# A change to a kernel

A Trainium2 kernel in Tile. Each change is traced through the code before it is run; then its result is given, and at the end why.

## The inputs

From the reference program:

~~~python
D_MODEL = 1024
BATCH = 1
SEQ = 1024
DEPTH = 2
GRID_W = 64
CTX_LEN = 256
N_MIXERS = 4
Q_BLOCK = 128
ROPE_THETA = 10000.0
NORM_EPS = 1e-6
CONV_WIDTH = 31
CONV_PAD = CONV_WIDTH // 2
GQA_HEADS = 16
GQA_KV_HEADS = 4
GQA_GROUP = GQA_HEADS // GQA_KV_HEADS
GQA_HEAD_DIM = D_MODEL // GQA_HEADS
POOL_WINDOWS = (2, 4, 8, 16)
POOL_GROUP = D_MODEL // len(POOL_WINDOWS)
MLA_HEADS = 16
MLA_NOPE = 64
MLA_ROPE = 32
MLA_V = 64
MLA_QK = MLA_NOPE + MLA_ROPE
MLA_Q_LORA = 768
MLA_KV_LORA = 256
D_FF = 4 * D_MODEL
N_CONV = (DEPTH + 3) // N_MIXERS
N_GQA = (DEPTH + 2) // N_MIXERS
N_POOL = (DEPTH + 1) // N_MIXERS
N_MLA = DEPTH // N_MIXERS
kernel_name = 'hybrid_interleaved_dit_ctx_prefix'
~~~

The reference program's inputs, by name, type and shape:

~~~text
x: float32 [1, 1024, 1024]
c: float32 [1, 1024]
ctx: float32 [1, 256, 1024]
c_ctx: float32 [1024]
norm1_g: float32 [2, 1024]
norm2_g: float32 [2, 1024]
w_mod: float32 [2, 1024, 6144]
b_mod: float32 [2, 6144]
w_ff1: float32 [2, 1024, 4096]
w_ff2: float32 [2, 4096, 1024]
conv_w_pw1: float32 [1, 1024, 2048]
conv_w_dw: float32 [1, 31, 1024]
conv_b_dw: float32 [1, 1024]
conv_ln_g: float32 [1, 1024]
conv_ln_b: float32 [1, 1024]
conv_w_pw2: float32 [1, 1024, 1024]
gqa_w_qkv: float32 [1, 1024, 1536]
gqa_q_norm: float32 [1, 64]
gqa_k_norm: float32 [1, 64]
gqa_w_o: float32 [1, 1024, 1024]
pool_w: float32 [0, 4, 256, 256]
pool_scale: float32 [0, 1024]
mla_w_dq: float32 [0, 1024, 768]
mla_q_lora_norm: float32 [0, 768]
mla_w_uq: float32 [0, 768, 1536]
mla_w_dkv: float32 [0, 1024, 288]
mla_kv_lora_norm: float32 [0, 256]
mla_w_ukv: float32 [0, 256, 2048]
mla_q_norm: float32 [0, 96]
mla_k_norm: float32 [0, 96]
mla_w_o: float32 [0, 1024, 1024]
~~~

## The kernel

This version passes the check below. Parts that the changes do not touch are left out, as marked.

~~~python
import math
from contextlib import ExitStack
import numpy as np
import concourse.bass as bass
import concourse.tile as tile
from concourse import mybir
from concourse.masks import make_identity
F32 = mybir.dt.float32
F32R = mybir.dt.float32r
BF16 = mybir.dt.bfloat16
AF = mybir.ActivationFunctionType
ALU = mybir.AluOpType
AX = mybir.AxisListType
PSUM = bass.MemoryType.PSUM
DRAM = bass.MemoryType.DRAM
P = 128
D = 1024
KT = D // P
SEQ = 1024
CTX = 256
TOK = SEQ + CTX
NF = 32
TAPS = 31
HALO = TAPS
HEADS = 16
KVH = 4
GRP = HEADS // KVH
HD = 64
EPS = 1e-6
PW = [[(0, 432)], [(432, 608), (1024, 1280)], [(608, 1024)]]
OB = [[(0, 416)], [(416, 592), (1024, 1280)], [(592, 1024)]]
BW = 432
UW = 494
UPOS = [[31], [31, 222], [31]]
CVN = [432, 464, 432]
CVP = [[(16, 0, 416)], [(0, 0, 176), (207, 176, 256)], [(0, 0, 432)]]
def size(blk):
    return sum(e - s for s, e in blk)
def segs_of(blk):
    out, a = [], 0
    for s, e in blk:
        out.append((a, e - s, int(s >= SEQ)))
        a += e - s
    return out
VEC = {}
_off = 0
for _n, _w in [("n1", 16), ("n2", 16), ("bmod", 96), ("bdw", 8), ("lng", 8), ("lnb", 8), ("taps", 8 * TAPS)]:
    VEC[_n] = (_off, _w)
    _off += _w
NVEC = _off
class Kern:
    def __init__(self, ctx, tc, A, out):
        self.ctx, self.tc, self.nc, self.A, self.out = ctx, tc, tc.nc, A, out
        self.bg = []
        self.credit = 0.0
    def pump(self, budget):
        self.credit = min(self.credit + budget, 8.0)
        while self.credit > 0 and self.bg:
            for g in list(self.bg):
                try:
                    v = next(g)
                except StopIteration:
                    self.bg.remove(g)
                    break
                if v is not None:
                    self.credit -= v
                    break
            else:
                return
    def drain(self, g):
        while g in self.bg:
            self.pump(8.0)
    def run(self, g):
        for _ in g:
            pass
    def unit(self, src, ring=None):
        nc = self.nc
        pool, rb, wb = ring or self.ring
        with self.tc.high_priority(self.ahead):
            raw = pool.tile([P, 1024], F32, tag="raw", name="raw", bufs=rb)
            nc.sync.dma_start(out=raw, in_=src)
            w = pool.tile([P, 2, 1024], F32R, tag="wsp", name="wsp", bufs=wb)
            nc.scalar.activation(w[:, 0], raw, AF.Copy)
            nc.gpsimd.tensor_tensor(w[:, 1], raw, w[:, 0].bitcast(F32), ALU.subtract)
        return w
    def kunit(self, src, ring=None):
        return self.unit(src, ring).rearrange("p s (k m) -> p s k m", k=KT)
    def mm3(self, ps, pairs, first=True, last=True):
        n = len(pairs)
        mm = self.nc.tensor.matmul
        for i, ((wh, wl), (ah, al)) in enumerate(pairs):
            mm(ps, lhsT=wh, rhs=ah, start=first and i == 0, stop=False)
            mm(ps, lhsT=wl, rhs=ah, start=False, stop=False)
            mm(ps, lhsT=wh, rhs=al, start=False, stop=last and i == n - 1)
    def kpairs(self, w, a, N):
        return [((w[:, 0, k], w[:, 1, k]), (a[:, 0, k, :N], a[:, 1, k, :N])) for k in range(KT)]
    def small_rstd(self, v, tag):
        nc = self.nc
        sh = list(v.shape)
        w = sh[0]
        s = self.small.tile([P] + sh[1:], F32, tag=tag + "s", name="rs_s")[:w]
        y = self.small.tile([P] + sh[1:], F32, tag=tag + "y", name="rs_y")[:w]
        nc.scalar.activation(s, v, AF.Sqrt)
        nc.vector.reciprocal(y, s)
        nc.vector.tensor_tensor(s, v, y, ALU.mult)
        nc.vector.scalar_tensor_tensor(s, s, -0.5, y, ALU.mult, ALU.mult)
        nc.vector.scalar_tensor_tensor(y, s, 1.5, y, ALU.add, ALU.mult)
        return y
    def rstd_spread(self, acc, N):
        nc = self.nc
        w = -(-N // 4)
        assert 4 * w == N
        st = self.ps_st.tile([P, 4], F32, tag="st", name="st")
# ... lines 114 to 116 left out
        v = self.small.tile([P, 4], F32, tag="v4", name="v4")[:w]
        nc.vector.tensor_scalar(v, st[:w], 1.0 / D, EPS, ALU.mult, ALU.add)
        r = self.small_rstd(v, "r4")
        dg = self.tmp.tile([P, 512], F32, tag="tmp", name="dg")
# ... lines 121 to 123 left out
        rb = self.ps_rb.tile([P, 512], F32, tag="rb", name="rb")
        nc.tensor.matmul(rb[:, :N], lhsT=self.ones[:w, :], rhs=dg[:w, :N], start=True, stop=True)
        return rb
    def sumsq(self, get, N, box):
        nc = self.nc
        acc = [self.tmp.tile([P, 512], F32, tag="acc", name="acc%d" % i, bufs=3) for i in range(2)]
        for k in range(KT):
# ... lines 131 to 133 left out
            else:
                sq = self.tmp.tile([P, 512], F32, tag="tmp", name="sq")
# ... lines 136 to 141 left out
    def modnorm(self, get, N, segs, G, S, dst, inplace=False, dve_lo=(), wait=None):
# ... lines 143 to 145 left out
        rb = self.rstd_spread(box[0], N)
# ... lines 147 to 153 left out
        for k in range(KT):
            t = self.tmp.tile([P, 512], F32, tag="tmp", name="t")
            src = t[:, :N]
            if inplace:
                src = get(k)
            else:
                nc.vector.tensor_tensor(t[:, :N], rb[:, :N], get(k), ALU.mult)
            for a, n, c in segs:
                nc.vector.tensor_scalar(t[:, a:a + n], src[:, a:a + n], G[c][:, k:k + 1], S[c][:, k:k + 1],
                                        ALU.mult, ALU.add)
            nc.scalar.activation(dst[:, 0, k, :N], t[:, :N], AF.Copy)
            (nc.vector if k in dve_lo else nc.gpsimd).tensor_tensor(
                dst[:, 1, k, :N], t[:, :N], dst[:, 0, k, :N].bitcast(F32), ALU.subtract)
            yield 0.4 if inplace else 0.9
    def col(self, m, j):
        return m[:, j * 8:j * 8 + 8]
    def mod_done(self, i, j, dst, src=None):
        nc = self.nc
        o = VEC["bmod"][0] + i * 48 + j * 8
        d = self.col(dst, j)
        nc.vector.tensor_tensor(d, d if src is None else src, self.vec[:, o:o + 8], ALU.add)
        if j in (1, 4):
            g = VEC["n1" if j == 1 else "n2"][0] + i * 8
            nc.vector.scalar_tensor_tensor(d, d, 1.0, self.vec[:, g:g + 8], ALU.add, ALU.mult)
    def mods(self, i, chunks, cond, dst):
        nc = self.nc
        sc = self.cp.tile([P, D], F32, tag="sc", name="sc")
        nc.sync.dma_start(out=sc, in_=self.A[cond].broadcast_to([P, D]))
        nc.scalar.activation(sc, sc, AF.Silu)
        for j in chunks:
            for u in range(8):
                pool, rb, _ = self.ring
                raw = pool.tile([P, 1024], F32, tag="raw", name="rawm", bufs=rb)
                nc.sync.dma_start(out=raw, in_=self.A["wmod"][i, j * 8 + u])
                scr = self.small.tile([P, 1024], BF16, tag="scr", name="scr", bufs=1)
                nc.vector.tensor_tensor_reduce(scr, raw, sc, 1.0, 0.0, ALU.mult, ALU.add,
                                               accum_out=dst[:, j * 8 + u:j * 8 + u + 1])
                yield 1.2
            self.mod_done(i, j, dst)
            yield 0.2
    def first_mods(self):
        nc = self.nc
        cc = self.cp.tile([P, KT, 2], F32, tag="cc", name="cc")
        nc.sync.dma_start(out=cc, in_=self.A["ccol"])
        nc.scalar.activation(cc, cc, AF.Silu)
        rows = [self.ps_mm.tile([P, 512], F32, tag="mm", name="row") for _ in range(4)]
        pool, rb, _ = self.ring
        for kk in range(4):
            for c in range(4):
                raw = pool.tile([P, 2, 512], F32, tag="raw", name="rawm", bufs=rb)
                nc.sync.dma_start(out=raw, in_=self.A["wmod0"][c, kk].rearrange("p (k n) -> p k n", k=2))
                for z in range(2):
                    k = 2 * kk + z
                    nc.tensor.matmul(rows[c][0:2, :], lhsT=cc[:, k], rhs=raw[:, z], start=k == 0, stop=k == KT - 1)
        yield
        tp = self.ps_st.tile([P, 16, 2], F32, tag="st", name="tpm")
        for c in range(4):
            r = self.tmp.tile([P, 512], F32, tag="tmp", name="mrow")
            if c % 2:
                nc.vector.tensor_copy(r[0:2], rows[c][0:2])
            else:
                nc.scalar.activation(r[0:2], rows[c][0:2], AF.Copy)
            for z in range(4):
                nc.tensor.transpose(tp[:, 4 * c + z], r[0:2, z * P:(z + 1) * P], self.ident[0:2, 0:2])
        for q, dst in enumerate((self.m0, self.c0)):
            for j in range(2):
                self.mod_done(0, j, dst, tp[:, 8 * j:8 * j + 8, q])
    def mlp(self, i, X, h, N, segs, gates, budget, hook=None, done=None, ring2=None):
        nc = self.nc
        CH = 4
        for c in range(NF // CH):
            hT = []
            for f in range(c * CH, c * CH + CH):
                w = self.kunit(self.A["w1"][i, f])
                ps = self.ps_mm.tile([P, 512], F32, tag="mm", name="ps")
                self.mm3(ps[:, :N], self.kpairs(w, h, N))
                r = self.tmp.tile([P, 512], F32, tag="tmp", name="r")
                s = self.tmp.tile([P, 512], F32, tag="tmp", name="s")
                ht = self.hp.tile([P, 2, self.hw], F32R, tag="ht", name="ht")
                nc.scalar.activation(r[:, :N], ps[:, :N], AF.Relu)
                nc.scalar.activation(ht[:, 0, :N], r[:, :N], AF.Square)
                nc.scalar.activation(s[:, :N], r[:, :N], AF.Square)
                nc.vector.tensor_tensor(ht[:, 1, :N], s[:, :N], ht[:, 0, :N].bitcast(F32), ALU.subtract)
                hT.append(ht)
                self.pump(budget)
            ws = [self.unit(self.A["w2"][i, f], ring2) for f in range(c * CH, c * CH + CH)]
            for m2 in range(0, KT, 2):
                pss = [self.ps_mm.tile([P, 512], F32, tag="mm", name="ps") for _ in range(2)]
                for part in (range(0, CH - 1), range(CH - 1, CH)):
                    for z in range(2):
                        ms = slice((m2 + z) * P, (m2 + z + 1) * P)
                        self.mm3(pss[z][:, :N], [((ws[q][:, 0, ms], ws[q][:, 1, ms]),
                                                  (hT[q][:, 0, :N], hT[q][:, 1, :N])) for q in part],
                                 first=part[0] == 0, last=part[-1] == CH - 1)
                for z in range(2):
                    m = m2 + z
                    for a, n, cc in segs:
                        nc.vector.scalar_tensor_tensor(X[:, m, a:a + n], pss[z][:, a:a + n], gates[cc][:, m:m + 1],
                                                       X[:, m, a:a + n], ALU.mult, ALU.add)
                    if done and c == NF // CH - 1:
                        done(m)
                    self.pump(budget * 0.4)
            if hook:
                hook(c)
    def xu(self, name, width=BW):
        return self.xp.tile([P, KT * UW], F32, tag="xu", name=name)[:, :KT * width].rearrange("p (k n) -> p k n", k=KT)
    def load_x(self, name, blk, parts=1):
        x = self.xu(name)
        st = KT // parts
        for q in range(parts):
            ks = slice(q * st, (q + 1) * st)
            a = 0
            for s, e in blk:
                self.nc.sync.dma_start(out=x[:, ks, a:a + e - s], in_=self.A["x"][:, ks, s:e])
                a += e - s
        return x
    def norm1_block(self, b, **kw):
        x = self.load_x("xn", PW[b], 4 if b == 0 else 1)
        h = self.hl.tile([P, 2, KT, BW], F32R, tag="hl", name="h1")
        self.h1[b] = h
        N = size(PW[b])
        yield from self.modnorm(lambda k: x[:, k, :N], N, segs_of(PW[b]),
                                [self.col(self.m0, 1), self.col(self.c0, 1)],
                                [self.col(self.m0, 0), self.col(self.c0, 0)], h, inplace=True, **kw)
    def pw1(self, b, budget, after=None):
        nc = self.nc
        N = size(PW[b])
        h = self.h1[b]
        u = self.xu("u", UW)
        self.u[b] = u
        self.udone[b] = 0
        if b == 0:
            nc.gpsimd.memset(u[:, :, 0:HALO], 0.0)
        else:
            n0 = PW[b - 1][0][1] - PW[b - 1][0][0]
            nc.vector.tensor_copy(u[:, :, 0:HALO], self.u[b - 1][:, :, n0:n0 + HALO])
        if b == 1:
            nc.gpsimd.memset(u[:, :, 207:222], 0.0)
            nc.gpsimd.memset(u[:, :, 478:494], 0.0)
        if b == 2:
            nc.gpsimd.memset(u[:, :, 447:462], 0.0)
        for ct in range(KT):
            pss = []
            for half in range(2):
                w = self.kunit(self.A["pw1"][2 * ct + half])
                ps = self.ps_mm.tile([P, 512], F32, tag="mm", name="ps")
                self.mm3(ps[:, :N], self.kpairs(w, h, N))
                pss.append(ps)
                self.pump(budget)
            sg = self.tmp.tile([P, 512], F32, tag="tmp", name="sg")
            nc.scalar.activation(sg[:, :N], pss[1][:, :N], AF.Sigmoid)
            for (a, n, _), o in zip(segs_of(PW[b]), UPOS[b]):
                nc.vector.tensor_tensor(u[:, ct, o:o + n], pss[0][:, a:a + n], sg[:, a:a + n], ALU.mult)
            self.udone[b] = ct + 1
            if after:
                after(ct)
    def conv_block(self, b):
        nc = self.nc
        N = CVN[b]
        off = CVP[b][0][0]
        N -= off
        to, bo = VEC["taps"][0], VEC["bdw"][0]
        vs = None
        for c2 in range(0, KT, 2):
            while self.udone.get(b, 0) < c2 + 2:
                yield None
            u = self.u[b]
            if vs is None:
                vs = self.tmp.tile([P, 512], F32, tag="acc", name="vs", bufs=3)
            acc = [self.ps_cv.tile([P, 512], F32, tag="cv", name="cv") for _ in range(2)]
            for j in range(TAPS):
                for z in range(2):
                    ct = c2 + z
                    src = u[:, ct, off + j:off + j + N]
                    tap = self.vec[:, to + ct * TAPS + j:to + ct * TAPS + j + 1]
                    if j == 0:
                        nc.vector.tensor_scalar(acc[z][:, :N], src, tap, self.vec[:, bo + ct:bo + ct + 1],
                                                ALU.mult, ALU.add)
                    else:
                        dst = acc[z][:, :N] if j < TAPS - 1 else u[:, ct, off + 30:off + 30 + N]
                        nc.vector.scalar_tensor_tensor(dst, src, tap, acc[z][:, :N], ALU.mult, ALU.add)
                    yield 0.52
                if j == TAPS - 2 and b < 2:
                    while b + 1 not in self.u:
                        yield None
            for z in range(2):
                v = u[:, c2 + z, off + 30:off + 30 + N]
                if c2 + z == 0:
                    nc.scalar.activation(vs[:, :N], v, AF.Copy)
                else:
                    nc.gpsimd.tensor_tensor(vs[:, :N], vs[:, :N], v, ALU.add)
        mu = self.ps_rb.tile([P, 512], F32, tag="rb", name="mu")
        nc.tensor.matmul(mu[:, :N], lhsT=self.onesd, rhs=vs[:, :N], start=True, stop=True)
        V = lambda k: u[:, k, off + 30:off + 30 + N]
        NS = -(-N // 4) * 4
        VS = lambda k: u[:, k, off + 30:off + 30 + NS]
        for k in range(KT):
            nc.vector.tensor_tensor(V(k), mu[:, :N], V(k), ALU.subtract)
            yield 0.55
        box = []
        yield from self.sumsq(VS, NS, box)
        rb = self.rstd_spread(box[0], NS)
        yield 1.5
        s = self.hl.tile([P, 2, KT, BW], F32R, tag="hl", name="s1")
        self.s1[b] = s
        lb = VEC["lnb"][0]
        nn = size(OB[b])
        for k in range(KT):
            nc.vector.tensor_tensor(V(k), rb[:, :N], V(k), ALU.mult)
            t = self.tmp.tile([P, 512], F32, tag="tmp", name="t")
            for a, o, n in CVP[b]:
                nc.scalar.activation(t[:, o:o + n], u[:, k, 30 + a:30 + a + n], AF.Silu,
                                     bias=self.vec[:, lb + k:lb + k + 1], scale=self.nlg[:, k:k + 1])
            nc.scalar.activation(s[:, 0, k, :nn], t[:, :nn], AF.Copy)
            nc.gpsimd.tensor_tensor(s[:, 1, k, :nn], t[:, :nn], s[:, 0, k, :nn].bitcast(F32), ALU.subtract)
            yield 0.55
    def pw2(self, b, budget=0.0):
        nc = self.nc
        N = size(OB[b])
        X = self.load_x("X", OB[b])
        self.X[b] = X
        s = self.s1[b]
        for m in range(KT):
            w = self.kunit(self.A["pw2"][m])
            ps = self.ps_mm.tile([P, 512], F32, tag="mm", name="ps")
            self.mm3(ps[:, :N], self.kpairs(w, s, N))
            for a, n, cc in segs_of(OB[b]):
                g = self.col([self.m0, self.c0][cc], 2)
                nc.vector.scalar_tensor_tensor(X[:, m, a:a + n], ps[:, a:a + n], g[:, m:m + 1], X[:, m, a:a + n],
                                               ALU.mult, ALU.add)
            self.pump(budget)
    def norm2_block(self, b, **kw):
        N = size(OB[b])
        X = self.X[b]
        h = self.hl.tile([P, 2, KT, BW], F32R, tag="hl", name="h2")
        self.h2[b] = h
        yield from self.modnorm(lambda k: X[:, k, :N], N, segs_of(OB[b]),
                                [self.col(self.m0, 4), self.col(self.c0, 4)],
                                [self.col(self.m0, 3), self.col(self.c0, 3)], h, **kw)
    def pools(self, c0):
        def pool(name, bufs, **kw):
            return c0.enter_context(self.tc.tile_pool(name=name, bufs=bufs, reuse_waits="tile", **kw))
        return pool
    def layer0(self):
        nc, tc = self.nc, self.tc
        with ExitStack() as c0:
            pool = self.pools(c0)
            self.ring, self.ahead = (pool("w0", 1), 2, 5), 80
            self.xp = pool("xu0", 4)
            self.hl = pool("hl0", 2)
            self.hp, self.hw = pool("ht0", 4), BW
            self.tmp = pool("tmp0", 5)
            self.small = pool("small0", 2)
            self.cp = pool("cond", 1)
            self.ps_mm = pool("mm0", 4, space=PSUM)
            self.ps_cv = pool("cv0", 2, space=PSUM)
            self.ps_st = pool("st0", 1, space=PSUM)
            self.ps_rb = pool("rb0", 1, space=PSUM)
            self.h1, self.u, self.udone, self.s1, self.X, self.h2 = {}, {}, {}, {}, {}, {}
            fm = self.first_mods()
            next(fm)
            self.run(self.norm1_block(0, dve_lo=(1, 3, 5, 7), wait=lambda: self.run(fm)))
            conv = [self.conv_block(b) for b in range(3)]
            n1 = [None, self.norm1_block(1), self.norm1_block(2)]
            ml0 = self.mods(0, [2, 4, 3, 5], "c", self.m0)
            mc0 = self.mods(0, [2, 4, 3, 5], "cctx", self.c0)
            ml1 = self.mods(1, [1, 0, 2, 4, 3, 5], "c", self.m1)
            mc1 = self.mods(1, [1, 0], "cctx", self.c1)
            self.bg = [n1[1], conv[0], ml0, conv[1]]
            self.pw1(0, 4.0)
            self.drain(n1[1])
            self.bg.insert(0, n1[2])
            self.pw1(1, 4.0)
            self.drain(n1[2])
            self.pw1(2, 4.0)
            self.drain(conv[0])
            self.drain(ml0)
            self.bg += [mc0, conv[2], ml1, mc1]
            self.pw2(0)
            self.run(self.norm2_block(0, dve_lo=(1, 3, 5, 7)))
            n2 = {}
            def hook_for(b):
                def hook(c):
                    if b < 2 and c == 4:
                        self.drain(conv[b + 1])
                        self.drain(mc0)
                        self.pw2(b + 1)
                        n2[b] = self.norm2_block(b + 1)
                        self.bg.insert(0, n2[b])
                    if b < 2 and c == 7:
                        self.drain(n2[b])
                    if b == 2 and c == 0:
                        self.drain(ml1)
                        self.drain(mc1)
                        self.qkv_setup()
                        n2["A"] = self.qkv_norm("A", [(0, 384)])
                        self.bg.insert(0, n2["A"])
                    if b == 2 and c == 2:
                        self.drain(n2["A"])
                        q = self.qkv_mm("A", (0, 1, 2))
                        self.qkv_mm_run(q)
                    if b == 2 and c == 4:
                        n2["D"] = self.qkv_norm("D", [(384, 512), (1024, 1280)])
                        self.bg.insert(0, n2["D"])
                return hook
            for b in range(3):
                X, N = self.X[b], size(OB[b])
                self.mlp(0, X, self.h2[b], N, segs_of(OB[b]), [self.col(self.m0, 5), self.col(self.c0, 5)],
                         3.6, hook_for(b),
                         lambda m, b=b, X=X, N=N: nc.sync.dma_start(out=self.xs[b][:, m], in_=X[:, m, :N]))
            while self.bg:
                self.pump(8.0)
            self.qkv_mm_run(self.qkv_mm("D", (0,)))
            self.run(self.qkv_norm("C1", [(512, 768)], dve_lo=(1, 3, 5, 7)))
            self.qkv_mm_run(self.qkv_mm("D", (1, 2)))
            self.run(self.qkv_norm("C2", [(768, 1024)], dve_lo=(1, 3, 5, 7)))
            self.qkv_mm_run(self.qkv_mm("C1", (0,)))
            self.qkv_mm_run(self.qkv_mm("C2", (0,)))
            self.qkv_mm_run(self.qkv_mm("C1", (1, 2)))
            self.qkv_mm_run(self.qkv_mm("C2", (1, 2)))
    def load_xs(self, dst, blk, ks=slice(0, KT)):
        a = 0
        for s, e in blk:
            for b in range(3):
                o = 0
                for s0, e0 in OB[b]:
                    lo, hi = max(s, s0), min(e, e0)
                    if lo < hi:
                        self.nc.sync.dma_start(out=dst[:, :, a + lo - s:a + hi - s],
                                               in_=self.xs[b][:, ks, o + lo - s0:o + hi - s0])
                    o += e0 - s0
            a += e - s
    def qkv_setup(self):
        nc = self.nc
        aux = self.xu("aux", UW).rearrange("p k n -> p (k n)")
        cs = aux[:, 0:1024].rearrange("p (a t d) -> p a t d", a=2, t=8)
        gb = aux[:, 1024:1280].rearrange("p (a d) -> p a d", a=4)
        nc.sync.dma_start(out=cs, in_=self.A["rope"])
        for i, n in enumerate(("gq", "gqs", "gk", "gks")):
            nc.sync.dma_start(out=gb[:, i], in_=self.A[n].broadcast_to([P, HD]))
        self.gk = gb[:, 2]
        tabs = []
        for i in range(4):
            t = aux[:, 1280 + 512 * i:1792 + 512 * i].rearrange("p (t d) -> p t d", t=8)
            nc.gpsimd.tensor_tensor(t, cs[:, i % 2], gb[:, i].unsqueeze(1).broadcast_to([P, 8, HD]), ALU.mult)
            tabs.append(t)
        self.Cq, self.Sq, self.Ck, self.Sk = tabs
        qo = self.xu("qo", UW).rearrange("p k n -> p (k n)")
        h3 = lambda o, h: qo[:, o:o + h * P].rearrange("p (h d) -> p h d", h=h)
        self.qo = {"ks": [h3(0, 4)], "vt": [h3(512, 4)], "qs": [h3(1024, 8)], "sb": [h3(2048, 4), h3(2560, 4), h3(3072, 4)]}
        self.qn = {k: 0 for k in self.qo}
        self.hq = {}
    def qtile(self, tag):
        self.qn[tag] += 1
        return self.qo[tag][self.qn[tag] % len(self.qo[tag])]
    def qk_post(self, ps, nh, gain, rope, dst):
        nc = self.nc
        W = nh * HD
        tmp = lambda n: self.tmp.tile([P, 512], F32, tag="tmp", name=n)
        sq = tmp("sq")
        nc.scalar.activation(sq[:, :W], ps[:, :W], AF.Square)
        v = self.small.tile([P, nh], F32, tag="vh%d" % nh, name="vh")
        h3 = lambda t: t[:, :W].rearrange("p (h d) -> p h d", h=nh)
        nc.vector.reduce_sum(v, h3(sq), axis=AX.X)
        nc.vector.tensor_scalar(v, v, 1.0 / HD, EPS, ALU.mult, ALU.add)
        r = self.small_rstd(v, "rh%d" % nh)
        kn, o = tmp("kn"), tmp("o")
        nc.vector.tensor_tensor(h3(kn), h3(ps), r.unsqueeze(2).broadcast_to([P, nh, HD]), ALU.mult)
        if rope is None:
            nc.vector.tensor_tensor(h3(o), h3(kn), gain.unsqueeze(1).broadcast_to([P, nh, HD]), ALU.mult)
        else:
            C, S = rope
            t2 = tmp("t2")
            nc.gpsimd.tensor_tensor(h3(o), h3(kn), C.unsqueeze(1).broadcast_to([P, nh, HD]), ALU.mult)
            v5 = lambda t: t[:, :W].rearrange("p (h r a d) -> p h r a d", h=nh, r=2, a=2)
            S4 = S.rearrange("p (r a d) -> p r a d", r=2, a=2)
            for a in range(2):
                nc.vector.tensor_tensor(v5(t2)[:, :, :, a], v5(kn)[:, :, :, 1 - a],
                                        S4[:, :, a].unsqueeze(1).broadcast_to([P, nh, 2, 16]), ALU.mult)
            nc.vector.tensor_tensor(o[:, :W], o[:, :W], t2[:, :W], ALU.add)
        nc.scalar.activation(dst[:, :, 0:HD].bitcast(F32R), h3(o), AF.Copy)
        nc.vector.tensor_tensor(dst[:, :, HD:P].bitcast(F32R), h3(o), dst[:, :, 0:HD], ALU.subtract)
    def transpose_out(self, src, nh, dram, base, t0):
        nc = self.nc
        for q in range(0, nh, 4):
            tp = self.ps_cv.tile([P, 4, P], F32, tag="cv", name="tp")
            for z in range(4):
                nc.tensor.transpose(tp[:, z], src[:, q + z], self.ident)
            sb = self.qtile("sb")
            nc.scalar.activation(sb, tp, AF.Copy)
            nc.sync.dma_start(out=dram[base + q:base + q + 4, :, t0:t0 + P].rearrange("h p t -> p h t"), in_=sb)
    def qkv_norm(self, name, blk, **kw):
        N = size(blk)
        x = self.xu("x1")
        self.load_xs(x, blk)
        h = self.hl.tile([P, 2, KT, BW], F32R, tag="hl", name="hq")
        self.hq[name] = (h, blk)
        yield from self.modnorm(lambda k: x[:, k, :N], N, segs_of(blk),
                                [self.col(self.m1, 1), self.col(self.c1, 1)],
                                [self.col(self.m1, 0), self.col(self.c1, 0)], h, inplace=True, **kw)
    def qkv_mm(self, name, gs):
        nc = self.nc
        h, blk = self.hq[name]
        toks = [t for s, e in blk for t in range(s, e, P)]
        for g in gs:
            tiles = [(i, t) for i, t in enumerate(toks) if g == 0 or t < SEQ]
            pss = {i: self.ps_mm.tile([P, 512], F32, tag="mm", name="pa") for i, _ in tiles}
            for kk in range(4):
                w = self.unit(self.A["qkv"][g * 4 + kk]).rearrange("p s (k m) -> p s k m", k=2)
                for i, _ in tiles:
                    tk = slice(i * P, (i + 1) * P)
                    self.mm3(pss[i], [((h[:, 0, 2 * kk + z, tk], h[:, 1, 2 * kk + z, tk]), (w[:, 0, z], w[:, 1, z]))
                                      for z in range(2)], first=kk == 0, last=kk == 3)
                yield
            for i, t in tiles:
                gt = t // P
                if g == 0:
                    ks = self.qtile("ks")
                    self.qk_post(pss[i], KVH, self.gk, (self.Ck[:, gt], self.Sk[:, gt]) if t < SEQ else None, ks)
                    vt = self.qtile("vt")
                    vps = pss[i][:, 256:512].rearrange("p (h d) -> p h d", h=KVH)
                    nc.scalar.activation(vt[:, :, 0:HD].bitcast(F32R), vps, AF.Copy)
                    nc.vector.tensor_tensor(vt[:, :, HD:P].bitcast(F32R), vps, vt[:, :, 0:HD], ALU.subtract)
                    nc.sync.dma_start(out=self.vs[:, gt], in_=vt)
                    self.transpose_out(ks, KVH, self.kt, 0, t)
                else:
                    qs = self.qtile("qs")
                    self.qk_post(pss[i], 8, None, (self.Cq[:, gt], self.Sq[:, gt]), qs)
                    self.transpose_out(qs, 8, self.qt, (g - 1) * 8, t)
                yield
    def qkv_mm_run(self, g):
        for _ in g:
            pass
    def attention(self, hA, wA):
        nc, tc = self.nc, self.tc
        NK = TOK // P
        self.ahead = 60
        with ExitStack() as c0:
            pool = self.pools(c0)
            kv = pool("kv", 1)
            qp = pool("q", 2)
# ... lines 595 to 600 left out
            KA = kv.tile([P, KVH, TOK], F32R, name="KA")
            KB = kv.tile([P, KVH, TOK], F32R, name="KB")
            V = kv.tile([P, NK, KVH, 192], F32R, name="V")
            QBs = [kv.tile([P, GRP, 512], F32R, name="QB%d" % i) for i in range(2)]
            Ms = [kv.tile([P, 4, GRP, 32], F32, name="M%d" % i) for i in range(2)]
            for h in range(KVH):
                nc.gpsimd.dma_start(out=KA[:, h], in_=self.kt[h])
            nc.gpsimd.memset(KB[HD:P].bitcast(F32), 0.0)
            nc.gpsimd.memset(KB[HD:HD + 1].bitcast(F32), 1.0)
            for t in QBs:
                nc.gpsimd.memset(t[HD:P].bitcast(F32), 0.0)
            for t in Ms:
                nc.gpsimd.memset(t, 0.0)
            nc.gpsimd.memset(V[:, :, :, 0:HD].bitcast(F32), 1.0)
            sel = kv.tile([P, 2, P], F32, name="sel")
            nc.gpsimd.memset(sel, 0.0)
            for z in range(2):
                for y in range(2):
                    r = 64 * z + 32 * y
                    nc.gpsimd.memset(sel[r:r + 1, z, 64 * y:64 * y + 64], 1.0)
            def load_q(blk, g):
                t = slice(blk * 512, blk * 512 + 512)
                src = self.qt[g * GRP:(g + 1) * GRP, :, t].rearrange("h p t -> p h t")
                QA = qp.tile([P, GRP, 512], F32R, tag="qa", name="QA")
                nc.gpsimd.dma_start(out=QA[0:HD], in_=src[0:HD])
                nc.gpsimd.dma_start(out=QA[HD:P], in_=src[0:HD])
                QB = QBs[(blk * KVH + g) % 2]
                nc.gpsimd.dma_start(out=QB[0:HD], in_=src[HD:P])
                return QA, QB
            def maxima(blk, g, QA, QB):
                M = Ms[(blk * KVH + g) % 2]
                m3 = xo.tile([P, 4, GRP, 3], F32, tag="m3", name="m3")
                for qt in range(4):
                    for j in range(GRP):
                        for c, (k, n) in enumerate(((0, 512), (512, 512), (1024, 256))):
                            s = ps_m.tile([P, 512], F32, tag="pm", name="s")
# ... lines 637 to 641 left out
                tp = ps_m.tile([P, 4, P], F32, tag="pm", name="tpm")
# ... lines 643 to 648 left out
            def wo(blk, at):
                for m in range(KT):
                    w = self.kunit(self.A["wo"][m], wA)
                    y = ps_m.tile([P, 512], F32, tag="pm", name="y")
                    self.mm3(y, self.kpairs(w, at, 512))
                    x = xo.tile([P, 1, 512], F32, tag="x", name="x")
                    self.load_xs(x, [(blk * 512, blk * 512 + 512)], slice(m, m + 1))
                    nc.vector.scalar_tensor_tensor(x[:, 0], y, self.col(self.m1, 2)[:, m:m + 1], x[:, 0], ALU.mult, ALU.add)
                    nc.sync.dma_start(out=self.xs2[blk][:, m], in_=x[:, 0])
                    yield
            def stage1(g, j, kt, QA, QB, n):
                s = ps_s.tile([P, 512], F32, tag="ps", name="sT")
# ... lines 661 to 663 left out
                e = ep.tile([P, 512], F32, tag="e", name="e")
                nc.scalar.activation(e, s, AF.Exp, scale=0.125)
                p = pp.tile([P, 2, 512], F32R, tag="p", name="p")
# ... lines 667 to 672 left out
            def stage2(g, kt, p, O):
                a, z = kt == 0, kt == NK - 1
                nc.tensor.matmul(O[0], lhsT=V[:, kt, g, 64:192], rhs=p[:, 0], start=a, stop=z)
                nc.tensor.matmul(O[1], lhsT=self.half, rhs=p[:, 0], start=a, stop=False)
                nc.tensor.matmul(O[1], lhsT=V[:, kt, g, 0:128], rhs=p[:, 1], start=False, stop=z)
            half = kv.tile([P, P], F32R, name="half")
# ... lines 679 to 682 left out
            def finish(blk, g, j, O):
                if j == 0:
                    state["SG"] = xo.tile([P, 512], F32, tag="sg", name="SG")
                    state["of"] = []
                if j % 2 == 0:
                    state["of"].append(xo.tile([P, 512], F32, tag="of", name="of"))
                of = state["of"][-1]
                r0 = (j % 2) * HD
                t0 = ep.tile([P, 512], F32, tag="e", name="t0")
                t1 = ep.tile([P, 512], F32, tag="e", name="t1")
# ... lines 693 to 697 left out
                if j == GRP - 1:
                    SG = state["SG"]
                    nc.vector.reciprocal(SG, SG)
                    if g == 0:
                        state["at"] = hA.tile([P, 2, KT, 512], F32R, tag="h", name="at")
                    at = state["at"]
                    for z in range(2):
                        of = state["of"][z]
                        rb = ps_m.tile([P, 512], F32, tag="pm", name="rb")
# ... lines 707 to 711 left out
            LAG = 2
# ... lines 713 to 720 left out
            def retire():
                blk, g, j, kt, p, O = pend.pop(0)
                stage2(g, kt, p, O)
                if kt == NK - 1:
                    finish(blk, g, j, O)
                    if blk == 0 and g == KVH - 1 and j == GRP - 1:
                        side.append(wo(0, state["at"]))
            for i, (blk, g) in enumerate(order):
                QA, QB = q[(blk, g)]
                mx = None
                if i + 1 < len(order):
                    q[order[i + 1]] = load_q(*order[i + 1])
                    mx = maxima(*order[i + 1], *q[order[i + 1]])
                step = 0
                for j in range(GRP):
                    O = [ps_o.tile([P, 512], F32, tag="o%d" % y, name="O%d" % y) for y in range(2)]
                    for kt in range(NK):
                        pend.append((blk, g, j, kt, stage1(g, j, kt, QA, QB, n), O))
                        n += 1
                        if len(pend) > LAG:
                            retire()
                        step += 1
                        if mx and step * 17 // 38 > (step - 1) * 17 // 38:
                            next(mx, None)
                        if side and step % 4 == 3:
                            try:
                                next(side[0])
                            except StopIteration:
                                side.pop(0)
                for _ in mx or ():
                    pass
            while pend:
                retire()
            return state["at"]
    def mlp1(self, at, hA, wA):
        nc, tc = self.nc, self.tc
        with ExitStack() as c0:
            pool = self.pools(c0)
            self.ring, self.ahead = wA, 80
            wB = (pool("w3", 1), 2, 4)
            xp = pool("x3", 2)
            hB = pool("h3", 1)
            self.hp, self.hw = pool("ht3", 4), 512
            self.tmp = pool("tmp3", 5)
            self.small = pool("small3", 2)
            self.ps_mm = pool("mm3", 6, space=PSUM)
            self.ps_st = pool("st3", 1, space=PSUM)
            self.ps_rb = pool("rb3", 1, space=PSUM)
            X = [xp.tile([P, KT, 512], F32, tag="X", name="X%d" % i) for i in range(2)]
            for k in range(0, KT, 2):
                nc.sync.dma_start(out=X[0][:, k:k + 2], in_=self.xs2[0][:, k:k + 2])
            self.load_xs(X[1], [(512, 1024)])
            h0 = hB.tile([P, 2, KT, 512], F32R, tag="h", name="h0")
            def norm(i, h, **kw):
                return self.modnorm(lambda k: X[i][:, k], 512, [(0, 512, 0)], [self.col(self.m1, 4)],
                                    [self.col(self.m1, 3)], h, **kw)
            self.bg = [norm(0, h0, dve_lo=(1, 3, 5, 7))]
            for m in range(KT):
                w = self.kunit(self.A["wo"][m])
                y = self.ps_mm.tile([P, 512], F32, tag="mm", name="y")
                self.mm3(y, self.kpairs(w, at, 512))
                nc.vector.scalar_tensor_tensor(X[1][:, m], y, self.col(self.m1, 2)[:, m:m + 1], X[1][:, m],
                                               ALU.mult, ALU.add)
                self.pump(4.0)
            while self.bg:
                self.pump(8.0)
            h1 = hA.tile([P, 2, KT, 512], F32R, tag="h", name="h1")
            self.bg = [norm(1, h1)]
            for blk in range(2):
                self.mlp(1, X[blk], (h0, h1)[blk], 512, [(0, 512, 0)], [self.col(self.m1, 5)], 3.0, None,
                         lambda m, blk=blk: nc.sync.dma_start(out=self.out[:, m, blk * 512:(blk + 1) * 512],
                                                              in_=X[blk][:, m]), ring2=wB)
    def build(self):
        nc, tc, ctx = self.nc, self.tc, self.ctx
        const = ctx.enter_context(tc.tile_pool(name="const", bufs=1))
        dr = ctx.enter_context(tc.tile_pool(name="scratch", bufs=1, space=DRAM))
        self.vec = const.tile([P, NVEC], F32, name="vec")
        nc.sync.dma_start(out=self.vec, in_=self.A["vec"])
        self.ident = const.tile([P, P], F32, name="ident")
        make_identity(nc, self.ident)
        self.ones = const.tile([P, P], F32, name="ones")
        nc.vector.memset(self.ones, 1.0)
        self.onesd = const.tile([P, P], F32, name="onesd")
        nc.vector.memset(self.onesd, 1.0 / D)
        self.nlg = const.tile([P, KT], F32, name="nlg")
        lg = VEC["lng"][0]
        nc.vector.tensor_scalar(self.nlg, self.vec[:, lg:lg + KT], -1.0, None, ALU.mult)
        self.m0 = const.tile([P, 48], F32, name="m0")
        self.c0 = const.tile([P, 48], F32, name="c0")
        self.m1 = const.tile([P, 48], F32, name="m1")
        self.c1 = const.tile([P, 16], F32, name="c1")
        self.xs = [dr.tile([P, KT, size(b)], F32, name="xs%d" % i) for i, b in enumerate(OB)]
        self.xs2 = [dr.tile([P, KT, 512], F32, name="xs2_0")]
        self.kt = dr.tile([KVH, P, TOK], F32, name="kt")
        self.qt = dr.tile([HEADS, P, SEQ], F32, name="qt")
        self.vs = dr.tile([P, TOK // P, KVH, P], F32, name="vs")
        self.layer0()
        with ExitStack() as c1:
            pool = self.pools(c1)
            hA = pool("hA", 1)
            wA = (pool("wA", 1), 2, 2)
            at = self.attention(hA, wA)
            self.mlp1(at, hA, wA)
def layout(i):
    f = lambda n: np.asarray(i[n])
    c = np.ascontiguousarray
    d = {}
    x = np.concatenate([f("x")[0], f("ctx")[0]], 0)
    d["x"] = c(x.T.reshape(KT, P, TOK).transpose(1, 0, 2))
    d["c"] = c(f("c").reshape(1, D))
    d["cctx"] = c(f("c_ctx").reshape(1, D))
    d["ccol"] = c(np.stack([f("c").reshape(KT, P).T, f("c_ctx").reshape(KT, P).T], 2))
    d["wmod0"] = c(f("w_mod")[0][:, :2048].reshape(4, 2, P, 4, 512).transpose(3, 0, 2, 1, 4).reshape(4, 4, P, 1024))
    d["wmod"] = c(f("w_mod").transpose(0, 2, 1).reshape(2, 48, P, D))
    w = f("conv_w_pw1")[0].reshape(KT, P, 2, KT, P)
    d["pw1"] = c(w.transpose(3, 2, 1, 0, 4).reshape(16, P, 1024))
    d["pw2"] = c(f("conv_w_pw2")[0].reshape(KT, P, KT, P).transpose(2, 1, 0, 3).reshape(KT, P, 1024))
    d["wo"] = c(f("gqa_w_o")[0].reshape(KT, P, KT, P).transpose(2, 1, 0, 3).reshape(KT, P, 1024))
    d["w1"] = c(f("w_ff1").reshape(2, KT, P, NF, P).transpose(0, 3, 2, 1, 4).reshape(2, NF, P, 1024))
    d["w2"] = c(f("w_ff2").reshape(2, NF, P, 1024))
    q = f("gqa_w_qkv")[0]
    q = np.concatenate([q[:, 1024:], q[:, :1024]], 1).reshape(4, 2, P, 3, 512)
    d["qkv"] = c(q.transpose(3, 0, 2, 1, 4).reshape(12, P, 1024))
    colv = lambda a: a.reshape(-1, P).T
    v = [colv(f("norm1_g")), colv(f("norm2_g")), colv(f("b_mod")), colv(f("conv_b_dw")), colv(f("conv_ln_g")),
         colv(f("conv_ln_b")), f("conv_w_dw")[0].reshape(TAPS, KT, P).transpose(2, 1, 0).reshape(P, KT * TAPS)]
    d["vec"] = c(np.concatenate(v, 1))
    swap = np.arange(HD).reshape(2, 2, 16)[:, ::-1].reshape(-1)
    for n, s in (("gq", "gqa_q_norm"), ("gk", "gqa_k_norm")):
        d[n] = c(f(s).reshape(1, HD))
        d[n + "s"] = c(f(s)[:, swap].reshape(1, HD))
    t = np.arange(SEQ)
    inv = np.float32(10000.0) ** (-np.arange(16, dtype=np.float32) / np.float32(16))
    ar = (t // 64).astype(np.float32)[:, None] * inv
    ac = (t % 64).astype(np.float32)[:, None] * inv
    cs = np.concatenate([np.cos(ar), np.cos(ar), np.cos(ac), np.cos(ac)], 1)
    sn = np.concatenate([-np.sin(ar), np.sin(ar), -np.sin(ac), np.sin(ac)], 1)
    tab = np.stack([cs, sn]).astype(np.float32)
    d["rope"] = c(tab.reshape(2, 8, P, HD).transpose(2, 0, 1, 3))
    return d
def kernel(**inputs):
# ... lines 862 to 865 left out
    A = {n: nc.dram_tensor("in_" + n, a.shape, mybir.dt.from_np(a.dtype), kind="ExternalInput").ap()
         for n, a in arrays.items()}
    out = nc.dram_tensor("out", (P, KT, SEQ), F32, kind="ExternalOutput").ap()
# ... lines 869 to 874 left out
~~~

## The check

Each version is built for the chip and then run in the instruction-level simulator with its race detector on. The run must end, and the outputs must be finite and agree with the reference within bounds. A version can fail by a data race, a semaphore race, a deadlock, NaN or inf, wrong values, a read of memory that it has not written, or a refusal by the build. The simulator fills memory that was never written with NaN and refuses most reads of bytes that still belong to an earlier tile. Tile gives a tile its slot at its first write; tiles of one tag take their slots in the order in which the code first writes them, while other ready work may be reordered; a deadlock over slots is found when the kernel is built.

## Change 1, to the kernel above

~~~diff
--- before.py
+++ after.py
@@ -1,5 +1,6 @@
 import math
 from contextlib import ExitStack
+from itertools import chain
 import numpy as np
 import concourse.bass as bass
 import concourse.tile as tile
@@ -70,10 +71,22 @@
     def drain(self, g):
         while g in self.bg:
             self.pump(8.0)
+    def weave(self, a, n):
+        i = 0
+        for v in a:
+            yield v
+            if v is not None:
+                i += 1
+                if i % n == 0:
+                    yield next(self.modq, 0.0)
+    def need(self, *keys):
+        for k in keys:
+            while k not in self.mdone:
+                next(self.modq)
     def run(self, g):
         for _ in g:
             pass
-    def unit(self, src, ring=None):
+    def unit(self, src, ring=None, eng=None):
         nc = self.nc
         pool, rb, wb = ring or self.ring
         with self.tc.high_priority(self.ahead):
@@ -81,10 +94,10 @@
             nc.sync.dma_start(out=raw, in_=src)
             w = pool.tile([P, 2, 1024], F32R, tag="wsp", name="wsp", bufs=wb)
             nc.scalar.activation(w[:, 0], raw, AF.Copy)
-            nc.gpsimd.tensor_tensor(w[:, 1], raw, w[:, 0].bitcast(F32), ALU.subtract)
+            (eng or nc.gpsimd).tensor_tensor(w[:, 1], raw, w[:, 0].bitcast(F32), ALU.subtract)
         return w
-    def kunit(self, src, ring=None):
-        return self.unit(src, ring).rearrange("p s (k m) -> p s k m", k=KT)
+    def kunit(self, src, ring=None, eng=None):
+        return self.unit(src, ring, eng).rearrange("p s (k m) -> p s k m", k=KT)
     def mm3(self, ps, pairs, first=True, last=True):
         n = len(pairs)
         mm = self.nc.tensor.matmul
@@ -183,13 +196,13 @@
         for j in chunks:
             for u in range(8):
                 pool, rb, _ = self.ring
-                raw = pool.tile([P, 1024], F32, tag="raw", name="rawm", bufs=rb)
+                raw = pool.tile([P, 1024], F32, tag="rawm", name="rawm", bufs=1)
                 nc.sync.dma_start(out=raw, in_=self.A["wmod"][i, j * 8 + u])
-                scr = self.small.tile([P, 1024], BF16, tag="scr", name="scr", bufs=1)
-                nc.vector.tensor_tensor_reduce(scr, raw, sc, 1.0, 0.0, ALU.mult, ALU.add,
+                nc.vector.tensor_tensor_reduce(raw, raw, sc, 1.0, 0.0, ALU.mult, ALU.add,
                                                accum_out=dst[:, j * 8 + u:j * 8 + u + 1])
                 yield 1.2
             self.mod_done(i, j, dst)
+            self.mdone.add((i, cond, j))
             yield 0.2
     def first_mods(self):
         nc = self.nc
@@ -218,13 +231,13 @@
         for q, dst in enumerate((self.m0, self.c0)):
             for j in range(2):
                 self.mod_done(0, j, dst, tp[:, 8 * j:8 * j + 8, q])
-    def mlp(self, i, X, h, N, segs, gates, budget, hook=None, done=None, ring2=None):
+    def mlp(self, i, X, h, N, segs, gates, budget, hook=None, done=None, ring2=None, eng=None):
         nc = self.nc
         CH = 4
         for c in range(NF // CH):
             hT = []
             for f in range(c * CH, c * CH + CH):
-                w = self.kunit(self.A["w1"][i, f])
+                w = self.kunit(self.A["w1"][i, f], None, eng)
                 ps = self.ps_mm.tile([P, 512], F32, tag="mm", name="ps")
                 self.mm3(ps[:, :N], self.kpairs(w, h, N))
                 r = self.tmp.tile([P, 512], F32, tag="tmp", name="r")
@@ -398,13 +411,14 @@
         nc, tc = self.nc, self.tc
         with ExitStack() as c0:
             pool = self.pools(c0)
-            self.ring, self.ahead = (pool("w0", 1), 2, 5), 80
-            self.xp = pool("xu0", 4)
+            self.ring, self.ahead = (pool("w0", 1), 3, 5), 80
+            self.xp = pool("xu0", 3)
             self.hl = pool("hl0", 2)
             self.hp, self.hw = pool("ht0", 4), BW
             self.tmp = pool("tmp0", 5)
             self.small = pool("small0", 2)
             self.cp = pool("cond", 1)
+            self.qo = pool("qo", 1)
             self.ps_mm = pool("mm0", 4, space=PSUM)
             self.ps_cv = pool("cv0", 2, space=PSUM)
             self.ps_st = pool("st0", 1, space=PSUM)
@@ -415,47 +429,48 @@
             self.run(self.norm1_block(0, dve_lo=(1, 3, 5, 7), wait=lambda: self.run(fm)))
             conv = [self.conv_block(b) for b in range(3)]
             n1 = [None, self.norm1_block(1), self.norm1_block(2)]
-            ml0 = self.mods(0, [2, 4, 3, 5], "c", self.m0)
-            mc0 = self.mods(0, [2, 4, 3, 5], "cctx", self.c0)
-            ml1 = self.mods(1, [1, 0, 2, 4, 3, 5], "c", self.m1)
-            mc1 = self.mods(1, [1, 0], "cctx", self.c1)
-            self.bg = [n1[1], conv[0], ml0, conv[1]]
+            self.mdone = set()
+            self.modq = chain(self.mods(0, [2, 4, 3, 5], "c", self.m0), self.mods(0, [2, 4, 3, 5], "cctx", self.c0),
+                              self.mods(1, [1, 0], "c", self.m1), self.mods(1, [1, 0], "cctx", self.c1),
+                              self.mods(1, [2, 4, 3, 5], "c", self.m1))
+            cv = [self.weave(conv[0], 10), self.weave(conv[1], 6), self.weave(conv[2], 12)]
+            self.bg = [n1[1], cv[0], cv[1]]
             self.pw1(0, 4.0)
             self.drain(n1[1])
             self.bg.insert(0, n1[2])
             self.pw1(1, 4.0)
             self.drain(n1[2])
             self.pw1(2, 4.0)
-            self.drain(conv[0])
-            self.drain(ml0)
-            self.bg += [mc0, conv[2], ml1, mc1]
+            self.drain(cv[0])
+            self.need((0, "c", 2), (0, "c", 4), (0, "c", 3))
+            self.bg += [cv[2]]
             self.pw2(0)
             self.run(self.norm2_block(0, dve_lo=(1, 3, 5, 7)))
             n2 = {}
             def hook_for(b):
                 def hook(c):
-                    if b < 2 and c == 4:
-                        self.drain(conv[b + 1])
-                        self.drain(mc0)
+                    if b < 2 and c == 5:
+                        self.drain(cv[b + 1])
+                        self.need((0, "cctx", 5))
                         self.pw2(b + 1)
                         n2[b] = self.norm2_block(b + 1)
                         self.bg.insert(0, n2[b])
                     if b < 2 and c == 7:
                         self.drain(n2[b])
-                    if b == 2 and c == 0:
-                        self.drain(ml1)
-                        self.drain(mc1)
+                    if b == 1 and c == 7:
+                        self.bg.append(self.modq)
+                    if b == 2 and c == 1:
+                        self.need((1, "cctx", 0))
                         self.qkv_setup()
                         n2["A"] = self.qkv_norm("A", [(0, 384)])
                         self.bg.insert(0, n2["A"])
-                    if b == 2 and c == 2:
+                    if b == 2 and c == 4:
                         self.drain(n2["A"])
-                        q = self.qkv_mm("A", (0, 1, 2))
-                        self.qkv_mm_run(q)
-                    if b == 2 and c == 4:
+                        self.run(self.qkv_mm("A", (0, 1, 2)))
                         n2["D"] = self.qkv_norm("D", [(384, 512), (1024, 1280)])
                         self.bg.insert(0, n2["D"])
                 return hook
+            self.need((0, "c", 5))
             for b in range(3):
                 X, N = self.X[b], size(OB[b])
                 self.mlp(0, X, self.h2[b], N, segs_of(OB[b]), [self.col(self.m0, 5), self.col(self.c0, 5)],
@@ -463,14 +478,14 @@
                          lambda m, b=b, X=X, N=N: nc.sync.dma_start(out=self.xs[b][:, m], in_=X[:, m, :N]))
             while self.bg:
                 self.pump(8.0)
-            self.qkv_mm_run(self.qkv_mm("D", (0,)))
+            self.run(self.qkv_mm("D", (0,)))
             self.run(self.qkv_norm("C1", [(512, 768)], dve_lo=(1, 3, 5, 7)))
-            self.qkv_mm_run(self.qkv_mm("D", (1, 2)))
+            self.run(self.qkv_mm("D", (1, 2)))
             self.run(self.qkv_norm("C2", [(768, 1024)], dve_lo=(1, 3, 5, 7)))
-            self.qkv_mm_run(self.qkv_mm("C1", (0,)))
-            self.qkv_mm_run(self.qkv_mm("C2", (0,)))
-            self.qkv_mm_run(self.qkv_mm("C1", (1, 2)))
-            self.qkv_mm_run(self.qkv_mm("C2", (1, 2)))
+            self.run(self.qkv_mm("C1", (0,)))
+            self.run(self.qkv_mm("C2", (0,)))
+            self.run(self.qkv_mm("C1", (1, 2)))
+            self.run(self.qkv_mm("C2", (1, 2)))
     def load_xs(self, dst, blk, ks=slice(0, KT)):
         a = 0
         for s, e in blk:
@@ -498,14 +513,10 @@
             nc.gpsimd.tensor_tensor(t, cs[:, i % 2], gb[:, i].unsqueeze(1).broadcast_to([P, 8, HD]), ALU.mult)
             tabs.append(t)
         self.Cq, self.Sq, self.Ck, self.Sk = tabs
-        qo = self.xu("qo", UW).rearrange("p k n -> p (k n)")
-        h3 = lambda o, h: qo[:, o:o + h * P].rearrange("p (h d) -> p h d", h=h)
-        self.qo = {"ks": [h3(0, 4)], "vt": [h3(512, 4)], "qs": [h3(1024, 8)], "sb": [h3(2048, 4), h3(2560, 4), h3(3072, 4)]}
-        self.qn = {k: 0 for k in self.qo}
         self.hq = {}
     def qtile(self, tag):
-        self.qn[tag] += 1
-        return self.qo[tag][self.qn[tag] % len(self.qo[tag])]
+        h = 8 if tag == "qs" else 4
+        return self.qo.tile([P, h, P], F32, tag=tag, name=tag)
     def qk_post(self, ps, nh, gain, rope, dst):
         nc = self.nc
         W = nh * HD
@@ -581,9 +592,6 @@
                     self.qk_post(pss[i], 8, None, (self.Cq[:, gt], self.Sq[:, gt]), qs)
                     self.transpose_out(qs, 8, self.qt, (g - 1) * 8, t)
                 yield
-    def qkv_mm_run(self, g):
-        for _ in g:
-            pass
     def attention(self, hA, wA):
         nc, tc = self.nc, self.tc
         NK = TOK // P
@@ -757,7 +765,7 @@
         with ExitStack() as c0:
             pool = self.pools(c0)
             self.ring, self.ahead = wA, 80
-            wB = (pool("w3", 1), 2, 4)
+            wB = (pool("w3", 1), 3, 4)
             xp = pool("x3", 2)
             hB = pool("h3", 1)
             self.hp, self.hw = pool("ht3", 4), 512
@@ -789,7 +797,7 @@
             for blk in range(2):
                 self.mlp(1, X[blk], (h0, h1)[blk], 512, [(0, 512, 0)], [self.col(self.m1, 5)], 3.0, None,
                          lambda m, blk=blk: nc.sync.dma_start(out=self.out[:, m, blk * 512:(blk + 1) * 512],
-                                                              in_=X[blk][:, m]), ring2=wB)
+                                                              in_=X[blk][:, m]), ring2=wB, eng=nc.vector)
     def build(self):
         nc, tc, ctx = self.nc, self.tc, self.ctx
         const = ctx.enter_context(tc.tile_pool(name="const", bufs=1))
@@ -818,7 +826,7 @@
         with ExitStack() as c1:
             pool = self.pools(c1)
             hA = pool("hA", 1)
-            wA = (pool("wA", 1), 2, 2)
+            wA = (pool("wA", 1), 3, 2)
             at = self.attention(hA, wA)
             self.mlp1(at, hA, wA)
 def layout(i):
~~~

### Trace

1. The diff, hunk by hunk.
   - `chain` is imported. `weave` and `need` are added. `unit`/`kunit` take `eng`.
   - `mods`: `raw` moves to tag `rawm`, one slot. `scr` goes, the reduce writes over `raw`, and `mdone` gets a key.
   - `mlp` passes `eng` to the w1 units only.
   - `layer0`: raw 2→3 slots, xu 4→3, new pool `qo`. The four `mods` generators become five in one chain, and the hooks move.
   - `qkv_setup` loses its big `qo` tile, and `qtile` draws from the pool. `qkv_mm_run` becomes `run`.
   - w3 raw 2→3, wA raw 2→3, `eng=nc.vector` in `mlp1`.

2. Three xu slots (8*494*4 = 15808 bytes each). Can a first write wait for a tile whose last reader comes later? First writes in order: xn0, u0 (the memset opens `pw1(0)`), xn1 fill three slots. u1 needs xn0, whose norm ran before `pw1(0)`. xn2 needs xn1, closed by `self.drain(n1[1])`. u2 needs xn2, closed by `self.drain(n1[2])`; u0 and u1 are then still live. X0 needs u0: `self.drain(cv[0])` precedes `pw2(0)`, and u0's halo was copied in `pw1(1)`. Live now: u1, u2, X0.

3. Continuing: at block 0, c==5, `self.drain(cv[b + 1])` ends conv 1, so X1 takes u1's place; live u2, X0, X1. X0 dies with block 0's stores. At block 1, c==5, conv 2 is drained and X2 has room. At block 2, c==1, X0, X1 and u2 have no reader still to be traced, so X2, `aux` and `x1` of A fit. D's `x1` comes after `self.drain(n2["A"])` and takes A's. C1 and C2 follow one another after block 2. The removed `qo` tile was the one that would not have fitted. No slot wait points at later code.

4. hl has two slots and the timing of the generators changed. Can `s1` be first written while two others are live? Conv 0 stops in its first pair at j==29 until `1 in self.u`, having used about 31 units plus 6 mods. It totals about 129 plus 25 mods at 1.2, near 158. `pw1(1)` and `pw1(2)` give 16*4 = 64 each, less the norm, so `s1` of block 0 comes at the earliest late in `pw1(2)`, where only h1[2] is live. During block 0, h2[0] and s1[1] live; s1[1] is read by `pw2(1)` before h2[1] is traced. Conv 2 gets only about 40 units in the rest of block 0, so s1[2] comes in block 1, with h2[1] live and h2[0] gone. A, D, C1, C2 follow the same two-at-a-time order.

5. Does `weave` interleave two convs in the two cv banks or the three `acc` slots? `pump` breaks after the first generator that yields a value, so cv[1] advances only while cv[0] yields None. That is in `pw1(0)`, when udone of block 1 is absent and cv[1] yields None too. Convs therefore run one after another. A norm needs two `acc` and a begun conv one `vs`: three in all. Each h2 norm starts after the earlier conv was drained, with at most a few units spent in the next.

6. Can `drain` or `need` spin, or raise? `pump` returns when all yield None. `drain(cv[0])` comes after u1 and u2 exist and all udone are 8, so no None remains. `need` calls `next(self.modq)` bare; a key is added before the last `yield 0.2`, so exhaustion implies every key is present. `weave` uses a default of 0.0, which is not None, and costs nothing. Nothing inside the chain calls `pump`, so it is not re-entered.

7. Modulation columns: who writes before the first read? `pw2(0)` reads m0 column 2, norm2 reads 4 and 3: `self.need((0, "c", 2), (0, "c", 4), (0, "c", 3))`. Block 0 gates read column 5: `self.need((0, "c", 5))` stands before the loop. Block 1 reads c0 in 2, 4, 3, 5: `self.need((0, "cctx", 5))`, the last of that generator. qkv norms read m1 and c1 columns 1 and 0: `need((1, "cctx", 0))`, and the m1 pair is earlier in the chain. m1 columns 2 to 5 are needed in attention and `mlp1`. The chain joins `bg` at block 1, c==7, and `while self.bg` finishes it. All close on program order that Tile tracks.

8. `rawm` in place: out and in0 are the same F32 bytes, at the same index, on VectorE. Neither 2×_2P nor any shifted overlap is involved; the Trainium skill's VectorE page gives two-tensor ops no two-port mode, and its overlap warning concerns shifted single-source copies. The sum goes to `accum_out` apart from it. The next DMA overwrites all of `rawm` after the reduce; one slot costs waiting only. `sc` has one slot, but its five users are sequential in the chain.

9. `qtile`: ks, vt, sb are [P,4,128], qs is [P,8,128]. `qk_post` writes 0:64 and 64:128 of every head, and vt likewise, so the transposes and DMA read written bytes. With one slot each, a next ks waits for transposes already traced; sb waits for its store. `self.qn` and `self.qo[...]` have no printed reader left.

10. `eng=nc.vector`: raw and `w[:, 0]` are SBUF at partition 0, output F32R in SBUF; same operands, legal on VectorE, and both start in one quadrant. w2 units keep GpSimd.

11. Space, layer 0, bytes per partition: w0 3*4096+5*8192+4096 = 57344; xu 47424; hl 55296; ht 13824; tmp and acc 16384; cond 4160; small 576; qo 10240; const 3808. Sum about 209060, against about 208 KiB by the Trainium skill's SBUF page. It is 576 above the passing sum (+8192, −15808, −2048, +10240). That leaves about 4 KB.

12. Space, `mlp1`: hA 32768, wA 12288+16384 = 28672, w3 12288+32768 = 45056, x3 32768, h3 32768, ht3 16384, tmp 16384, const 3808, small about 200: near 208800. It fits. For attention, wA grows by 4096; hA, wA, kv 93696, q 16384 and const give about 175300, while the ep, pp and xo pools stand in omitted lines, so that total cannot be formed.

13. Weighing: no fault certain on any schedule was found. The riskiest new access is X0's load into a three-slot xu pool, closed by `self.drain(cv[0])` ahead of `self.pw2(0)`. What remains open is the attention space total, where a refusal by the build would be the first failure. The forecast is that the version passes.

Verdict before the run: it passes the check (chance of passing: 82 in 100).

### Result

The version passed the check.

## Why change 1 passed

A near version deadlocked:

~~~text
DeadlockException: Deadlock detected!
Tile sc_2830 (needed by I-2831, InstDMACopy from kernel.py::192) is waiting for a slot of tag 'sc' (without tag= or offset=, a tile's tag is its name) of pool 'cond' (bufs=1); all of that tag's slots are held by sc_2455.
Tile rawm_2838 (needed by I-2839, InstDMACopy from kernel.py::198) is waiting for a slot of tag 'rawm' (without tag= or offset=, a tile's tag is its name) of pool 'w0' (bufs=1); all of that tag's slots are held by rawm_2833.
Tile X_4973 (needed by I-4974, InstDMACopy from kernel.py::277) is waiting for a slot of tag 'xu' of pool 'xu0' (bufs=3); all of that tag's slots are held by X_2461, u_1713, u_992.
[cut]
~~~

From that version to this one (the hunks that bear on the fault; 5 others are left out):

~~~diff
--- before.py
+++ after.py
@@ -72,14 +72,16 @@
         while g in self.bg:
             self.pump(8.0)
-    def weave(self, a, b, n):
+    def weave(self, a, n):
         i = 0
         for v in a:
             yield v
-            i += 1
-            if v is not None and i % n == 0:
-                w = next(b, None)
-                if w is not None:
-                    yield w
-        yield from b
+            if v is not None:
+                i += 1
+                if i % n == 0:
+                    yield next(self.modq, 0.0)
+    def need(self, *keys):
+        for k in keys:
+            while k not in self.mdone:
+                next(self.modq)
     def run(self, g):
         for _ in g:
@@ -427,11 +430,9 @@
             conv = [self.conv_block(b) for b in range(3)]
             n1 = [None, self.norm1_block(1), self.norm1_block(2)]
-            ml0 = self.mods(0, [2, 4, 3], "c", self.m0)
-            ml0b = self.mods(0, [5], "c", self.m0)
-            mc0 = self.mods(0, [2, 4, 3, 5], "cctx", self.c0)
-            ml1 = self.mods(1, [1, 0], "c", self.m1)
-            mc1 = self.mods(1, [1, 0], "cctx", self.c1)
-            ml1b = self.mods(1, [2, 4, 3, 5], "c", self.m1)
-            cv = [self.weave(conv[0], ml0, 9), self.weave(self.weave(conv[1], ml0b, 2), mc0, 7), conv[2]]
+            self.mdone = set()
+            self.modq = chain(self.mods(0, [2, 4, 3, 5], "c", self.m0), self.mods(0, [2, 4, 3, 5], "cctx", self.c0),
+                              self.mods(1, [1, 0], "c", self.m1), self.mods(1, [1, 0], "cctx", self.c1),
+                              self.mods(1, [2, 4, 3, 5], "c", self.m1))
+            cv = [self.weave(conv[0], 10), self.weave(conv[1], 6), self.weave(conv[2], 12)]
             self.bg = [n1[1], cv[0], cv[1]]
             self.pw1(0, 4.0)
~~~

The place that could most easily break is the single `sc` slot of pool `cond` together with the new single `rawm` slot. A `mods` generator holds its `sc` until its last reduce. If a second is started part-way through the first, it waits for that `sc`, and once its first `rawm` holds the only slot the first waits for it in turn.

In the near version `self.weave(self.weave(conv[1], ml0b, 2), mc0, 7)` does that. The message shows the two waits, and the owners are likely these. `sc_2455` belongs to `ml0b`. `mc0` opens `sc_2830`, which waits for `sc_2455`, and its `rawm_2833` already holds the only `rawm` slot while its reduce needs `sc_2830`. `ml0b`'s next `rawm_2838` waits for `rawm_2833`, so `sc_2455` is never freed. `X_4973` waiting on `xu` is likely a consequence.

Here `self.modq = chain(...)` finishes one `mods` before the next writes its `sc`. `weave`, `need` and `bg` all pull from that one iterator, so neither tag has two interleaved owners.

The kernel before the change also had one `sc` slot. There `pump` breaks after the first generator that yields a value, so its `mods` ran one after another. The rule that a tile gets its slot at its first write, in code order within a tag, is stated under "The check"; the message shows later tiles waiting while an earlier tile of the tag holds the slot.

On a chip. No chip run of this version is shown, and a pass in the simulator leaves that open.

The trace in hindsight. Step 8 decided it: "its five users are sequential in the chain". It applied that to `sc`, and it closes `rawm` too, though step 13 ranked the `xu` load as the riskiest access.

Step 4, "It totals about 129 plus 25 mods at 1.2", covers the taps alone (31*8*0.52 = 128.96). The printed yields after them add 8*0.55 + 1.5 + 8*0.55 = 10.3, besides `sumsq`. Its conclusion stands, since `s1` only comes later.

The sums in steps 11 and 12 recount. The pass settles the attention space total, which rested on left-out lines, and the `xu` and `hl` slot orders.

To carry over. When background generators that each hold a one-slot tile across yields are woven into other work, check that no two of them can be part-way at once, especially if they share a second one-slot tag; one sequential queue for all of them closes it here.
